# A change to a kernel

A Trainium2 kernel in raw Bass. Each change is traced through the code before it is run; then its result is given, and at the end why.

## The inputs

From the reference program:

~~~python
D_MODEL = 1024
BATCH = 1
SEQ = 256
DEPTH = 2
HEAD_DIM = 64
ROPE_DIM = HEAD_DIM // 4
ROPE_THETA = 500000.0
NORM_EPS = 1e-6
Q_BLOCK = 128
A_HEADS = D_MODEL // 128
A_WIDTH = A_HEADS * HEAD_DIM
A_PATTERNS = ((128, 1), (512, 4), (2048, 16))
B_WIDTH = D_MODEL - A_WIDTH
B_GROUP = 16
B_GROUPS = B_WIDTH // B_GROUP
B_STATE = 64
DT_MIN = 1e-3
DT_MAX = 1e-1
C_HEADS = D_MODEL // HEAD_DIM
C_NOPE = HEAD_DIM - ROPE_DIM
C_VDIM = HEAD_DIM
C_LATENT = D_MODEL // 4
IDX_HEADS = 8
IDX_DIM = 64
TOPK_MAX = 256
C_SPLITS = (C_HEADS * ROPE_DIM, C_HEADS * C_NOPE, C_LATENT, ROPE_DIM, IDX_HEADS * IDX_DIM, IDX_DIM)
C_IN = sum(C_SPLITS) + IDX_HEADS
FF_DENSE = ((8 * D_MODEL // 3 + 127) // 128) * 128
N_EXPERTS = 8
TOP_K_EXPERTS = 2
FF_EXPERT = 7 * D_MODEL // 2
kernel_name = 'hybrid_dilated_s5_dsa_moe_adaln'
~~~

The reference program's inputs, by name, type and shape:

~~~text
x: float32 [1, 256, 1024]
c: float32 [1, 1024]
w_ada: float32 [2, 1024, 6144]
b_ada: float32 [2, 6144]
g_mix: float32 [2, 1024]
g_ffn: float32 [2, 1024]
g_final: float32 [1024]
e_w_in: float32 [1, 1024, 2048]
e_w_out: float32 [1, 1024, 1024]
s5_a_re: float32 [1, 32, 64]
s5_a_im: float32 [1, 32, 64]
s5_log_dt: float32 [1, 32]
s5_b_re: float32 [1, 32, 64, 16]
s5_b_im: float32 [1, 32, 64, 16]
s5_c_re: float32 [1, 32, 16, 64]
s5_c_im: float32 [1, 32, 16, 64]
s5_d: float32 [1, 32, 16]
s5_w_glu: float32 [1, 512, 512]
s5_b_glu: float32 [1, 512]
ff_w_gate: float32 [1, 1024, 2816]
ff_w_up: float32 [1, 1024, 2816]
ff_w_down: float32 [1, 2816, 1024]
o_w_in: float32 [1, 1024, 1880]
o_w_out: float32 [1, 1024, 1024]
mla_g_kv: float32 [1, 256]
mla_w_uk: float32 [1, 256, 16, 48]
mla_w_uv: float32 [1, 256, 16, 64]
moe_w_router: float32 [1, 1024, 8]
moe_b_router: float32 [1, 8]
moe_w_gate: float32 [1, 8, 1024, 3584]
moe_w_up: float32 [1, 8, 1024, 3584]
moe_w_down: float32 [1, 8, 3584, 1024]
~~~

## The kernel

This version passes the check below. Parts that the changes do not touch are left out, as marked.

~~~python
import numpy as np
from contextlib import ExitStack
import concourse.bass as bass
from concourse import mybir
F32 = mybir.dt.float32
F32R = mybir.dt.float32r
U32 = mybir.dt.uint32
I32 = mybir.dt.int32
ALU = mybir.AluOpType
ACT = mybir.ActivationFunctionType
AX = mybir.AxisListType
P = 128
D = 1024
S = 256
NT = S // P
KD = D // P
# ... lines 17 to 30 left out
FF = 2816
FW = 512
FB = (FF + FW - 1) // FW
FL = FF - (FB - 1) * FW
# ... lines 35 to 40 left out
NCI = 4
NS0, NS1 = 5, 7
BROWS = 2 * 6 * KD
# ... lines 44 to 53 left out
C_ID, C_ONE, C_TRI = 0, P, 2 * P
# ... lines 55 to 96 left out
        self.eng, self.sem, self.n = eng, sem, 0
# ... lines 98 to 114 left out
def trunk(nc, A, out):
    ctx = ExitStack()
    with ctx:
        def sb(name, shape, dt=F32):
            return ctx.enter_context(nc.sbuf_tensor(name, shape, dt))
        def sem(name):
            return ctx.enter_context(nc.semaphore(name))
# ... lines 122 to 125 left out
        c_col = sb("c_col", [P, KD])
        g_col = sb("g_col", [P, 4, KD])
        bias_rows = sb("bias_rows", [P, P])
        mod_a = sb("mod_a", [P, 2, KD])
        mod_b = sb("mod_b", [P, 2, KD])
# ... lines 131 to 139 left out
        AT_UT, AT_ADA, AT_WIDE, AT_WORK = 0, KD * S, KD * S + 6 * D, KD * S + 6 * D + 2 * SLOT
# ... lines 141 to 145 left out
        ada = at("ada", AT_ADA, [P, 6 * D])
# ... lines 147 to 151 left out
        ps = [ctx.enter_context(nc.psum_tensor(f"ps{i}", [P, 512], F32)) for i in range(8)]
        ident = cst[:, C_ID:C_ID + P]
        ones = cst[:, C_ONE:C_ONE + P]
# ... lines 155 to 205 left out
        WI = Region(ada[:, 2 * 4 * S:2 * 4 * S + 2048], 2048)
# ... lines 207 to 235 left out
        f_ready = sem("f_ready")
        late_in = sem("late_in")
        fill = [sem(f"slot{i}_filled") for i in range(NS1)]
# ... lines 239 to 244 stand in the diff
        mod_summed = sem("mod_summed")
        mod_ready = sem("mod_ready")
        gate_ready = sem("gate_ready")
# ... lines 248 to 305 left out
        q_i = W1.take(NT, IH, HD)
        k_iw = W1.take(NT, 2 * HD + IH)
        selneg = W1.take(KW)
# ... lines 309 to 315 stand in the diff
        kT1 = WA1.take(8, S)
        v1 = WA1.take(NT, D)
        WX = Region(ada, 2 * 8 * S, 8 * S)
# ... lines 319 to 322 left out
        mid = W2.take(NT, FW)
# ... lines 324 to 348 left out
        rt = bias_rows[:, 0:NT * 48].rearrange("p (t i) -> p t i", t=NT)
        possel = W3.take(NT, E + 1)
        comb = W3.take(NT, E + 1)
        jobs = W3.take(3 * E)
        final_y = hn
        w_ada = A["w_ada"]
# ... lines 355 to 361 stand in the diff
        def push(slot, pieces, user):
            before = last[slot]
            fills[slot] += 16 * len(pieces)
            chunks = users["split"]
            users[user] += NCI if user == "split" else 1
            last[slot] = (user, users[user])
# ... lines 368 to 372 left out
        def item(srcs, k, n, user):
            s = n_item[0] % NS0
            n_item[0] += 1
# ... lines 376 to 384 stand in the diff
        HALVES = [(sec, half) for sec in (0, 1, 3, 4, 2, 5) for half in range(2)]
        for sec, half in HALVES[:4]:
            ada_item(0, sec, half)
        n_first = len(stream) + 1
        e_in = {i: e_in_item(i) for i in (3, 0, 1, 2)}
        glu_w = item(A["s5_w_glu"][0], 4, 512, "weights")
        for sec, half in HALVES[4:]:
            ada_item(0, sec, half)
        e_out = [item(A["e_w_out"][0, :, i * 512:(i + 1) * 512], KD, 512, "weights") for i in range(2)]
        def ff_pieces(kind, b, slot, n=FW):
            if kind in ("gate", "up"):
                return [(block_ap(slot, KD, n), kp(A["ff_w_" + kind][0])[:, :, bass.ds(b * FW, n)])]
            return [(block_ap(slot, n // P, D), kp(A["ff_w_down"][0, bass.ds(b * FW, n), :]))]
        FFK = ("gate", "down", "up")
        ff_slot = {k: (n_item[0] + j) % NS0 for k, j in (("gate", 0), ("up", 1), ("down", 3))}
        n_item[0] += 2
# ... lines 401 to 415 stand in the diff
        ff_last1 = {k: last[ff_slot[k]] for k in FFK}
        ff_chunks1 = users["split"]
        ff_chunk = {k: NCI * j for j, k in enumerate(FFK)}
        CB = 3 * NCI
        for k in FFK:
            fills[ff_slot[k]] += 16 * (FB - 1)
        users["split"] += CB * (FB - 1)
        for k in FFK:
            last[ff_slot[k]] = ("split", users["split"] - CB + ff_chunk[k] + NCI)
        stream.clear()
        ff_last = ff_static(("down",), FB - 1, FL)
        NQI, NCK, NQ0, NQ1 = IH * HD, LAT + ROPE + HD + IH, 256 + 2 * NOPE, 7 * NOPE
        o_w_in = kp(A["o_w_in"][0])
        def o_item(n, *cols):
# ... lines 430 to 435 left out
            return (n, push(s, pieces, "split"))
# ... lines 437 to 439 left out
        s = n_item[0] % NS0
        n_item[0] += 1
        uk_ap = slot_ap(s)[:, 0:2 * 768].rearrange("p (k n) -> p k n", k=2)
# ... lines 443 to 449 stand in the diff
        moe_last0 = list(last)
        moe_order = [(n_item[0] + j) % NS0 for j in range(NS0)]
        moe_c0 = users["split"]
        moe_fill0 = list(fills)
        moe_items = [("gate", 0), ("up", 0)]
        for b in range(1, MB):
            moe_items += [("gate", b), ("up", b), ("down", b - 1)]
        moe_items += [("down", MB - 1)]
# ... lines 458 to 461 left out
        moe_at = {it: i for i, it in enumerate(moe_items)}
        def ff_chunk_of(n):
            return lambda slot, c: (slot_ap(slot)[:, 2 * c * n:(2 * c + 2) * n], P)
        def ff_half_chunk(slot, c):
# ... lines 466 to 472 stand in the diff
        s5_dt = sem("s5_dt")
        s5_x = sem("s5_x")
        s5_mag = sem("s5_mag")
# ... lines 476 to 516 left out
        def _(sp):
            def load(entry):
                slot, pieces, before = entry
                if before is not None:
                    sp.wait_ge(used[before[0]], before[1])
                for dst, src in pieces:
                    sp.dma_start(dst, src).then_inc(fill[slot], 16)
            def small(name, src):
                at_, n = rows_at[name]
                sp.dma_start(vec_rows[at_:at_ + n, :], src.rearrange("o (k p) -> (o k) p", p=P)).then_inc(rows_in, 16)
# ... lines 527 to 530 left out
            sp.dma_start(bias_rows[0:BROWS, :], A["b_ada"].rearrange("l (k p) -> (l k) p", p=P)).then_inc(bias_in, 16)
            for e in static_before[:n_first]:
                load(e)
            sp.dma_start(cst[:, P:C_COS], A["consts"][:, P:C_COS]).then_inc(tables_in, 16)
            for e in static_before[n_first:]:
                load(e)
            def ff_load(k, b, n=FW):
                pieces = ff_pieces("down", b - 1, ff_slot[k]) if k == "down" else ff_pieces(k, b, ff_slot[k], n)
                for dst, src in pieces:
                    sp.dma_start(dst, src).then_inc(fill[ff_slot[k]], 16)
# ... lines 541 to 555 stand in the diff
                kind, b = moe_items[m]
                s = m % NS1
                if kind == "down":
                    src = A["moe_w_down"][0, bass.ds(e, 1), b * 512:(b + 1) * 512, :]
                    sp.dma_start(block_ap(s, 4, D), src.rearrange("e (k p) n -> p (e k) n", p=P)).then_inc(fill[s], 16)
                else:
                    src = A["moe_w_" + kind][0, bass.ds(e, 1), :, b * 512:(b + 1) * 512]
                    sp.dma_start(block_ap(s, KD, 512), src.rearrange("e (k p) n -> p (e k) n", p=P)).then_inc(fill[s], 16)
            for m in moe_order:
                sp.wait_ge(used[moe_last0[m][0]], moe_last0[m][1])
                moe_load(m, 0)
            sp.wait_ge(router_done, 1)
            for m in range(NS0, NS1):
                moe_load(m, 0)
            def moe_wait(m, e):
                sp.wait_ge(lo_ready, e * CE + (moe_c0 + NCI * (m - NS1 + 1)))
            with sp.Fori(0, E - 1) as e:
# ... lines 573 to 581 left out
            sp.wait_ge(tables_ready, 1)
            with sp.If(sp.value_load(job_tab[0:1, 2 * E:2 * E + 1], min_val=0, max_val=E) > 0):
                with sp.Fori(0, E) as e:
                    n_e = sp.value_load(job_tab[0:1, bass.ds(e, 1)], min_val=0, max_val=S)
                    with sp.If(n_e > OVER):
                        job = sp.value_load(job_tab[0:1, bass.ds(e + E, 1)], min_val=E, max_val=2 * E)
# ... lines 588 to 590 left out
            for t in range(NT):
                sp.wait_ge(y_final, t + 1)
                sp.dma_start(out_tok[:, t, :], final_y[:, t, :]).then_inc(out_stored, 16)
            sp.wait_ge(out_stored, 16 * NT)
        @block.gpsimd
        def _(pool):
# ... lines 597 to 601 left out
            def add(o, a, b):
# ... lines 603 to 610 left out
            with nc.allow_non_contiguous_dma(reason="small parameters"):
                pool.dma_start(w_r[:, :, :], A["moe_w_router"][0].rearrange("(k p) e -> p k e", p=P)).then_inc(late_in, 16)
                pool.dma_start(b_r[:, :], A["moe_b_router"].broadcast_to([P, E])).then_inc(late_in, 16)
# ... lines 614 to 625 left out
            nc.gpsimd.tensor_tensor(par(DEN), par(DEN), par(T2), ALU.add).then_inc(s5_den, 1)
            pool.wait_ge(cs_ready, 1)
            def power(n):
# ... lines 629 to 634 left out
                nc.gpsimd.tensor_scalar(powers[:, n + 1, 1, :], par(T2), 2.0, 0.0, ALU.mult, ALU.add).then_inc(powers_ready, 1)
# ... lines 636 to 661 left out
            pool.dma_start(gate_row[:, 0, :], A["g_final"].unsqueeze(0).broadcast_to([P, D])).then_inc(late_in, 16)
        @block.tensor
        def _(pe):
            mm = nc.tensor.matmul
            pending = [False]
            def release(w):
                if pending[0]:
                    w.then_inc(weights_used, int(pending[0]))
                    pending[0] = False
            def mm3(o, xh, xl, wh, wl, start, stop):
                mm(o, xh, wh, start=start, stop=False)
                mm(o, xh, wl, start=False, stop=False)
                return mm(o, xl, wh, start=False, stop=stop)
            def tr(o, i):
                n = i.shape[0]
                return nc.tensor.transpose(o, i, ident[0:n, 0:n])
            def s5_transposes():
                pe.wait_ge(s5_pads, 8)
                for i, bank in enumerate((5, 6, 7, 4)):
                    if i == 3:
                        pe.wait_ge(mod_ready, 1)
                    pad = (b_pad, c_pad)[i // 2]
                    for t in range(4):
                        w = tr(ps[bank][:, t * P:(t + 1) * P], pad[:, i % 2, t, :])
                    w.then_inc(s5_padT, 1)
            def matvec(i, bank):
                (ap, got), row = ada_items[i]
                arrived(got)
                for k in range(KD):
                    j = 32 * (k % 4)
                    w = mm(ps[bank][j:j + 32, :], c_col[:, k:k + 1].broadcast_to([P, 32]), ap[:, k, :],
                           start=k < 4, stop=False, tile_position=(0, j))
                    if k == 0:
                        release(w)
                for q in range(4):
                    j = 32 * q
                    w = mm(ps[bank][j:j + 32, q * P:(q + 1) * P], ident[0:BROWS, row + q:row + q + 1].broadcast_to([BROWS, 32]),
                           bias_rows[0:BROWS, :], start=False, stop=True, tile_position=(0, j))
                w.then_inc(ada_done, 1)
            def columns_of(i, part, bank, c):
                pe.wait_ge(part_ready, i + 1)
# ... lines 703 to 708 stand in the diff
            def norm(n, t, base=0):
                pe.wait_ge(hn_ready, NT * n + t + 1)
                for k in range(KD):
# ... lines 712 to 722 left out
            def arrived(got):
                pe.wait_ge(fill[got[0]], got[1])
            def scores_pair(n, qT_, kT_, pair, first=False):
                if not first:
                    pe.wait_ge(max_ready, n)
                for t in range(NT):
                    for i in range(2):
                        r = slice(HD * i, HD * i + HD)
                        w = mm(ps[i][:, KOFF[t]:KOFF[t] + KEYS[t]], qT_[r, pair, t * P:(t + 1) * P],
                               kT_[r, pair, 0:KEYS[t]], start=True, stop=True)
                        if t == 0 and i == 0:
                            release(w)
# ... lines 735 to 760 left out
            mm(ps[6][:, 0:G_S5], row_one, row_dt, start=True, stop=True).then_inc(dt_ready, 1)
# ... lines 762 to 773 left out
            columns_of(3, parts0[:, 3, :], 4, 12).then_inc(mod_summed, 1)
            pe.wait_ge(part_ready, 4)
            s5_transposes()
            pe.wait_ge(uT_ready, 8)
            def s_proj(c):
                ap, got = e_in[3]
# ... lines 780 to 786 left out
            def qkv(s):
                i, t, k = s // 16, (s % 16) // 8, s % 8
                ap, got = e_in[i]
# ... lines 790 to 862 left out
            def ada_step(i):
                part = parts_b[:, i % 2, :]
                if i < 4:
                    columns_of(4 + i, part, 7, 4 * i).then_inc(mod_summed, 1)
                else:
                    if i == 4:
                        pe.wait_ge(mod_ready, 2)
                    else:
                        pe.wait_ge(gate_ready, i - 4)
                    gate_of(4 + i, part, 7)
            def glu():
                pe.wait_ge(y_ready, 4)
                ap, got = glu_w
# ... lines 876 to 882 left out
            for pair in range(A_HEADS // 2):
# ... lines 884 to 888 left out
                else:
                    weigh_pair(a - 2, v_tok, pair - 1, 0)
                    ada_step(a - 2)
                for hh in (a, a + 1):
# ... lines 893 to 895 left out
                    else:
                        pe.wait_ge(part_ready, 4 + hh)
                    matvec(4 + hh, 6)
                    if hh == a and pair:
                        ada_step(a - 1)
            def e_out_part(n, t, ks):
                ap, got = e_out[n]
                arrived(got)
                for k in ks:
                    w = mm(ps[2 * n + t][:, :], catT[:, k, t * P:(t + 1) * P], ap[:, k, :], start=k == 4, stop=k == 3)
                    if k == ks[0]:
                        release(w)
                if 3 in ks:
                    w.then_inc(mix_out_done, 1)
            ada_step(A_HEADS - 2)
# ... lines 911 to 915 left out
            ada_step(A_HEADS - 1)
# ... lines 917 to 919 left out
            pe.wait_ge(gate_ready, 4)
            e_out_part(0, 0, (0, 1, 2, 3))
            e_out_part(1, 0, (0, 1, 2, 3))
            e_out_part(0, 1, (0, 1, 2, 3))
# ... lines 924 to 930 stand in the diff
                    for j, k in enumerate(ks):
                        w = mm3(o, xh(k, t), xl(k, t), rhs(w_hi, c, j), rhs(w_lo, c, j),
                                first and j == 0, final and j == len(ks) - 1)
# ... lines 934 to 942 left out
            def rows_of(q, bank, n, t, norm_n):
                for c in range(NCI):
                    pe.wait_ge(lo_ready, q + c + 1)
                    if c % 2 == 0:
                        pe.wait_ge(x_ready, 4 * (norm_n - 1) + 2 * t + c // 2 + 1)
                    for j in range(2):
# ... lines 949 to 954 stand in the diff
                for t in range(NT):
                    pe.wait_ge(mid_ready, u0 + t + 1)
                    for i in range(n // P):
                        w = tr(ps[2 + t][:, i * P:(i + 1) * P], mid[:, t, i * P:(i + 1) * P])
                    w.then_inc(midT_done, 1)
            def ff_down(q, u0, first):
                pe.wait_ge(midT_ready, u0 + 2)
                for c in range(NCI):
                    pe.wait_ge(lo_ready, q + c + 1)
                    for half in range(2):
                        a = half * 512
                        for t in range(NT):
                            w = mm3(ps[4 + 2 * t + half][:, :], mT_hi[:, t, c, :], mT_lo[:, t, c, :],
                                    w_hi[:, c, a:a + 512], w_lo[:, c, a:a + 512], first and c == 0, False)
                    w.then_inc(chunk_done, 1)
            def ff_down_last(q, u0):
                pe.wait_ge(midT_ready, u0 + 2)
                for c in range(NCI):
                    i, half = c // 2, c % 2
                    pe.wait_ge(lo_ready, q + c + 1)
# ... lines 975 to 978 left out
            def ff_block(i, first, n=FW):
                q = i * CB + ff_chunks1
                u0 = i * NT
                pe.wait_ge(silu_done, u0 + 2)
# ... lines 983 to 1014 stand in the diff
            o_rows(o_ck, (2, 3))
            o_rows(o_q[0], (4, 5))
            pe.wait_ge(ki_ready, 2)
# ... lines 1018 to 1028 left out
            def logits(pr):
# ... lines 1030 to 1033 left out
                for t in range(NT):
                    for i in range(2):
                        r = slice(HD * i, HD * i + HD)
                        w = mm(ps[2 + i][:, KOFF[t]:KOFF[t] + KEYS[t]], qiT[r, pr, t * P:(t + 1) * P], kiT[r, 0:KEYS[t]],
# ... lines 1038 to 1059 left out
            for i in range(4):
                t, half = i // 2, i % 2
                for k in range(2):
                    w = mm(ps[4 + i][:, 0:384], ckvT[:, k, t * P:(t + 1) * P], uk_ap[:, k, half * 384:(half + 1) * 384],
                           start=k == 0, stop=k == 1)
                    release(w)
# ... lines 1066 to 1068 left out
            for i in range(4):
                t, half = i // 2, i % 2
                for k in range(2):
                    w = mm(ps[i][:, :], ckvT[:, k, t * P:(t + 1) * P], uv_ap[:, k, half * 512:(half + 1) * 512],
# ... lines 1073 to 1077 left out
            for i, src in enumerate((q_tok, kcat)):
                for pr in range(8):
                    if i and pr % 2 == 0:
                        pe.wait_ge(qkT_ready, 4 + pr // 2 + 1)
                    for t in range(NT):
                        w = tr(ps[4 + pr // 2][:, (pr % 2) * S + t * P:(pr % 2) * S + (t + 1) * P],
                               src[:, t, 2 * pr:2 * pr + 2, :].rearrange("p h d -> p (h d)"))
                        release(w)
                    if pr % 2:
                        w.then_inc(qkT_done, 1)
            pe.wait_ge(v_ready, 4)
            pe.wait_ge(qkT_ready, 12)
# ... lines 1090 to 1118 stand in the diff
            def o_out_part(n, t):
                ap, got = o_out[n]
                arrived(got)
                for k in range(KD):
                    w = mm(ps[4 + 2 * n + t][:, :], ctxT[:, k, t * P:(t + 1) * P], ap[:, k, :], start=k == 0, stop=k == KD - 1)
                w.then_inc(mix_out_done, 1)
            def router(t):
                pe.wait_ge(uT_ready, 40 + KD * (t + 1))
                for k in range(KD):
                    w = mm(ps[4][:, t * E:(t + 1) * E], uT[:, k, t * P:(t + 1) * P], w_r[:, k, :],
                           start=k == 0, stop=k == KD - 1)
                    release(w)
                return w
            pe.wait_ge(gate_ready, 6)
# ... lines 1133 to 1144 left out
            mm(ps[5][:, 0:E], tri, member(0), start=True, stop=True)
            mm(ps[5][:, E:2 * E], tri, member(1), start=True, stop=False)
            mm(ps[5][:, E:2 * E], ones, member(0), start=False, stop=True)
            mm(ps[5][:, 2 * E:3 * E], ones, member(0), start=True, stop=False)
            mm(ps[5][:, 2 * E:3 * E], ones, member(1), start=False, stop=True).then_inc(pos_done, 1)
            def gather(g):
                pe.wait_ge(sel_ready, g + 1)
                for bank in range(2):
                    for k in range(4):
                        o = ps[6 + bank][:, k * P:(k + 1) * P]
                        d = slice((4 * bank + k) * P, (4 * bank + k + 1) * P)
# ... lines 1156 to 1164 left out
            def expert(job, g, gather_next):
# ... lines 1166 to 1178 left out
                def down(b, cs=range(NCI)):
                    pe.wait_ge(midT_ready, unit(b) + 1)
                    for c in cs:
                        pe.wait_ge(lo_ready, chunks("down", b) + (c + 1))
# ... lines 1183 to 1236 left out
        def _(act):
# ... lines 1238 to 1243 left out
            act.dma_start(ident, A["consts"][:, C_ID:C_ID + P]).then_inc(ident_in, 16)
# ... lines 1245 to 1254 left out
            fn(c_col[:, :], turned("c"), ACT.Silu).then_inc(c_ready, 1)
# ... lines 1256 to 1283 left out
            def s5_weights():
                for i, (dst, scale) in enumerate(((s5_bT[:, 0], 1.0), (s5_bT[:, 1], 1.0), (s5_cT[:, 0], 1.0),
                                                  (s5_cT[:, 1], -1.0), (s5_cT[:, 2], -1.0))):
                    bank = ps[(5, 6, 7, 7, 4)[i]]
                    act.wait_ge(s5_padT, (1, 2, 3, 3, 4)[i])
                    fn(dst, bank[:, :].rearrange("p (t q) -> p t q", t=4), ACT.Copy, scale=scale).then_inc(s5_wT_ready, 1)
            def part_out(i, part, bank, summed=0):
                act.wait_ge(ada_done, i + 1)
                if summed:
                    act.wait_ge(mod_summed, summed)
                fn(part, ps[bank][:, :], ACT.Copy).then_inc(part_ready, 1)
            def gate_out(row, half, bank, summed):
                act.wait_ge(mod_summed, summed)
                fn(gate_row[:, row, half * 512:(half + 1) * 512], ps[bank][:, :], ACT.Copy).then_inc(gate_ready, 1)
# ... lines 1298 to 1314 left out
            def norm_first_out():
                act.wait_ge(mod_ready, 1)
                for k in (0, 1, 4, 5):
                    act.wait_ge(hnT_done, k // 2 + 1)
                    fn(uT[:, k, :], ps[k // 2][:, (k % 2) * S:(k % 2 + 1) * S], ACT.Identity, scale=mod_a[:, 0, k:k + 1],
                       bias=mod_b[:, 0, k:k + 1]).then_inc(uT_ready, 1)
            def norm_out(n, t, base=0):
                m = n % 2
                act.wait_ge(mod_ready, n + 1)
                act.wait_ge(hnT_done, 4 * n + 2 * t + 1)
                for k in range(4):
                    fn(uT[:, k, t * P:(t + 1) * P], ps[base + 2 * t][:, k * P:(k + 1) * P], ACT.Identity,
                       scale=mod_a[:, m, k:k + 1], bias=mod_b[:, m, k:k + 1]).then_inc(uT_ready, 1)
# ... lines 1328 to 1338 left out
            def arrived(slot, value):
                act.wait_ge(fill[slot], value)
# ... lines 1341 to 1395 left out
            for pair in range(A_HEADS // 2):
# ... lines 1397 to 1409 left out
                part_out(4 + a, parts_b[:, 0, :], 6, a if a >= 2 else 0)
                if pair == 3:
                    gate_out(0, 1, 7, 7)
# ... lines 1413 to 1418 left out
            part_out(4 + A_HEADS - 1, parts_b[:, 1, :], 6, A_HEADS - 1)
            gate_out(1, 0, 7, 8)
            head_out(A_HEADS - 1, catT, A_HEADS // 2 - 1)
            gate_out(1, 1, 7, 9)
# ... lines 1423 to 1426 left out
            def silus(u0, w=FW):
                for t in range(NT):
                    fn(mid[:, t, 0:w], ps[t][:, 0:w], ACT.Silu).then_inc(silu_done, 1)
            def midT_high(u0, w=FW):
# ... lines 1431 to 1433 left out
            def ff_block(i, w=FW):
                q = i * CB + ff_chunks1
                v = lambda k: (ff_slot[k], i * 16 + (ff_fill1[k] + 16))
                item_high(q, *v("gate"), ff_chunk_of(w))
                midT_high(i * NT)
                item_high(q + NCI, *v("down"), moe_chunk)
                act.wait_ge(chunk_done, q + NCI)
                silus(i * NT + NT, w)
                item_high(q + 2 * NCI, *v("up"), ff_chunk_of(w))
            item_high(ff_first["gate"][2], *ff_first["gate"][:2], ff_chunk_of(FW))
            roots()
# ... lines 1445 to 1462 stand in the diff
            def o_high(it, chunks=range(NCI)):
                n, (slot, value, q) = it
                item_high(q, slot, value, ff_chunk_of(n), chunks)
# ... lines 1466 to 1515 left out
            for t in range(NT):
                act.wait_ge(kr_ready, t + 1)
                fn(kcat[:, t, :, 0:ROPE], kr_t[:, t, :].unsqueeze(1).broadcast_to([P, C_HEADS, ROPE]), ACT.Copy).then_inc(kr_set, 1)
# ... lines 1519 to 1532 left out
            exps(A_HEADS, True)
            exps(A_HEADS + 1, True)
            for pair in range(C_HEADS // 2):
# ... lines 1536 to 1545 stand in the diff
                    exps(n + 3, True)
                if pair:
                    head_out(n - 1, ctxT, pair - 1)
            head_out(A_HEADS + C_HEADS - 1, ctxT, C_HEADS // 2 - 1)
# ... lines 1550 to 1557 left out
            UF = FB * NT
            def slots_in(g):
                for i in range(2):
                    act.wait_ge(gather_done, g * 2 + (i + 1))
                    for k in range(4 * i, 4 * i + 4):
                        w = fn(x_e[:, k, :], ps[6 + i][:, (k % 4) * P:(k % 4 + 1) * P], ACT.Identity, scale=mod_a[:, 1, k:k + 1],
                               bias=mod_b[:, 1, k:k + 1])
# ... lines 1565 to 1569 left out
            def expert(job, g, gather_next):
                def convert(kind, b, cs=range(NCI)):
                    m = moe_at[kind, b]
                    item_high(job * CE + (moe_c0 + NCI * m), m % NS1,
                              job * (16 * PER) + (moe_fill0[m % NS1] + 16 * (m // NS1 + 1)), moe_chunk, cs)
                def silu_of(b):
                    act.wait_ge(chunk_done, job * CE + (moe_c0 + NCI * (moe_at["gate", b] + 1)))
# ... lines 1577 to 1603 left out
                if gather_next:
                    act.wait_ge(chunk_done, job * CE + (moe_c0 + NCI * (moe_at["up", MB - 1] + 1)))
                    slots_high(g + 1)
                convert("down", MB - 1, (2, 3))
# ... lines 1608 to 1613 left out
            with act.Fori(0, E) as e:
# ... lines 1615 to 1617 left out
            with act.If(n_over > 0):
                with act.Fori(0, E) as e:
# ... lines 1620 to 1629 left out
        def _(dve):
# ... lines 1631 to 1636 left out
            V.memset(row_one, 1.0)
            V.memset(eps[:, :], EPS).then_inc(eps_ready, 1)
            def columns(i, layer, summed, bank):
# ... lines 1640 to 1645 stand in the diff
                dve.wait_ge(hi_ready, q + 1)
                f = src.free_size()
                V.tensor_tensor(w_lo[0:n, c, 0:f], src, w_hi[0:n, c, 0:f].bitcast(F32), ALU.subtract).then_inc(lo_ready, 1)
            def item_low(q, slot, chunk, chunks=range(NCI)):
                for c in chunks:
                    low(q + c, c, *chunk(slot, c))
# ... lines 1652 to 1657 left out
            def norm_first_out():
                for k in (2, 3, 6, 7):
                    dve.wait_ge(hnT_done, k // 2 + 1)
                    V.tensor_scalar(uT[:, k, :], ps[k // 2][:, (k % 2) * S:(k % 2 + 1) * S], mod_a[:, 0, k:k + 1],
                                    mod_b[:, 0, k:k + 1], ALU.mult, ALU.add).then_inc(uT_ready, 1)
            def norm_out(n, t, base=0):
                m = n % 2
                dve.wait_ge(hnT_done, 4 * n + 2 * t + 2)
                for k in range(4, KD):
                    V.tensor_scalar(uT[:, k, t * P:(t + 1) * P], ps[base + 2 * t + 1][:, (k - 4) * P:(k - 3) * P],
                                    mod_a[:, m, k:k + 1], mod_b[:, m, k:k + 1], ALU.mult, ALU.add).then_inc(uT_ready, 1)
# ... lines 1669 to 1674 left out
            def rope(dst, src, t, n, sem_):
# ... lines 1676 to 1682 left out
                V.tensor_tensor(dst[:, :, HALF:ROPE], a, b, ALU.add).then_inc(sem_, 1)
# ... lines 1684 to 1709 left out
            def residual(t, gates, m, banks, base=None):
                dve.wait_ge(gate_ready, gates)
                for n in range(2):
# ... lines 1713 to 1717 left out
                    V.tensor_tensor(x, x, y, ALU.add).then_inc(h_ready, 1)
# ... lines 1719 to 1722 left out
            V.tensor_scalar(par(KK), par(ANG), 1 / (2 * np.pi), ROUND, ALU.mult, ALU.add).then_inc(s5_x, 1)
# ... lines 1724 to 1736 left out
            V.tensor_scalar(powers[:, 0, 0, :], par(CS), -2.0, 1.0, ALU.mult, ALU.add).then_inc(cs_ready, 1)
            dve.wait_ge(cs_ready, 1)
            def level(n):
# ... lines 1740 to 1749 left out
                if n == NLEV - 1:
                    columns(0, 0, 1, 4)
                    dve.wait_ge(mod_ready, 1)
# ... lines 1753 to 1812 left out
            def y_before_gelu(t):
                dve.wait_ge(y_part_done, 4 * t + 4)
                V.scalar_tensor_tensor(s5_y[:, t, :], s_inT[:, t, :], s5_d[:, t:t + 1], ps[7][:, (t % 2) * S:(t % 2 + 1) * S],
                                       ALU.mult, ALU.add).then_inc(y_pre, 1)
# ... lines 1817 to 1826 left out
            for pair in range(A_HEADS // 2):
# ... lines 1828 to 1833 left out
                for c in ((), (0, 1), (2, 3), ())[pair]:
                    t = hn.rearrange("p t d -> p (t d)")[:, c * S:(c + 1) * S]
                    dve.wait_ge(glu_exp, c + 1)
                    chained(V.tensor_scalar(t, t, 1.0, 3e38, ALU.add, ALU.min))
                    chained(V.reciprocal(t, t))
                    V.tensor_tensor(catT[:, 4 + c, :], t, s5_y[:, c, :], ALU.mult).then_inc(glu_ready, 1)
                if pair == 2:
                    columns(1, 0, 5, 7)
            item_low(ff_first["gate"][2], ff_first["gate"][0], ff_chunk_of(FW))
            for t in range(NT):
# ... lines 1844 to 1846 left out
                dve.wait_ge(mod_ready, 2)
                norm_split(1, t)
            item_low(ff_first["up"][2], ff_first["up"][0], ff_chunk_of(FW))
            def mids(u0, q, w=FW):
# ... lines 1851 to 1853 left out
                    V.tensor_tensor(mid[:, t, 0:w], mid[:, t, 0:w], ps[2 + t][:, 0:w], ALU.mult).then_inc(mid_ready, 1)
            def midT_low(u0, w=FW):
                for t in range(NT):
# ... lines 1857 to 1874 stand in the diff
            dve.wait_ge(chunk_done, ff_last["down"][2] + NCI)
            def o_low(it, chunks=range(NCI)):
                n, (slot, _, q) = it
                item_low(q, slot, ff_chunk_of(n), chunks)
# ... lines 1879 to 1901 left out
            def add_score(i):
                dve.wait_ge(relu_ready, i + 1)
                dve.wait_ge(ki_ready, 2)
                for t in range(NT):
# ... lines 1906 to 1909 left out
                    else:
                        w = V.scalar_tensor_tensor(score[:, c], sm[:, i % 2, c], wi, score[:, c], ALU.mult, ALU.add)
                w.then_inc(score_added, 1)
                dve.wait_ge(score_added, i + 1)
            o_low(o_qi)
            for t in range(NT):
                residual(t, 4, 1, (4 + 2 * t, 5 + 2 * t))
# ... lines 1917 to 1923 stand in the diff
            o_low(o_ck)
            q_index(0)
            o_low(o_q[0], (0,))
# ... lines 1927 to 1950 left out
            chained(V.tensor_tensor(score, score, cst[:, C_CB:C_CB + KW], ALU.add))
# ... lines 1952 to 1964 left out
            for pair in range(C_HEADS // 2):
                n = A_HEADS + 2 * pair
                weights_sum(n, True)
                weights_sum(n + 1, True)
# ... lines 1969 to 1976 stand in the diff
                norm_scale(3, t, 9 + t)
                dve.wait_ge(mod_ready, 4)
                norm_out(3, t)
            dve.wait_ge(router_done, 1)
            for t in range(NT):
                step(V.tensor_tensor(lg[:, t, :], ps[4][:, t * E:(t + 1) * E], b_r[:, :], ALU.add))
# ... lines 1983 to 1998 left out
            V.tensor_tensor(rt[:, :, 16:24], rt[:, :, 0:8], rt[:, :, 8:16], ALU.add).then_inc(member_ready, 1)
            dve.wait_ge(gap_exp, 1)
            chained(V.tensor_scalar(rt[:, :, 42:43], rt[:, :, 40:41], 1.0, None, ALU.add))
            chained(V.reciprocal(rt[:, :, 43:44], rt[:, :, 42:43]))
            chained(V.tensor_tensor(rt[:, :, 44:45], rt[:, :, 40:41], rt[:, :, 43:44], ALU.mult))
            for t in range(NT):
                chained(V.tensor_scalar(comb[:, t, 0:E], rt[:, t, 0:8], rt[:, t, 43:44], None, ALU.mult))
                chained(V.scalar_tensor_tensor(comb[:, t, 0:E], rt[:, t, 8:16], rt[:, t, 44:45], comb[:, t, 0:E], ALU.mult, ALU.add))
            dve.wait_ge(pos_done, 1)
            dve.wait_ge(member_ready, 1)
            for t in range(NT):
                chained(V.scalar_tensor_tensor(possel[:, t, 0:E], ps[5][:, t * E:(t + 1) * E], 1.0, rt[:, t, 16:24], ALU.add, ALU.mult))
            chained(V.tensor_scalar(possel[:, :, 0:E], possel[:, :, 0:E], -1.0, None, ALU.add))
# ... lines 2012 to 2040 left out
            def back(g, job):
# ... lines 2042 to 2044 left out
            def expert(job, e_next, g, gather_next):
# ... lines 2046 to 2048 left out
                def mids_of(b):
                    dve.wait_ge(chunk_done, job * CE + (moe_c0 + NCI * (moe_at["up", b] + 1)))
# ... lines 2051 to 2092 left out
            dve.wait_ge(gate_ready, 8)
# ... lines 2094 to 2103 left out
            def scattered(job, t, half, bank):
                dve.wait_ge(scatter_done, job * 4 + (2 * t + half + 1))
                y = h[:, t, half * 512:(half + 1) * 512]
                V.tensor_tensor(y, y, ps[bank][:, :], ALU.add).then_inc(scatter_added, 1)
# ... lines 2108 to 2165 left out
~~~

## The check

Each version is built for the chip and then run in the instruction-level simulator with its race detector on. The run must end, and the outputs must be finite and agree with the reference within bounds. A version can fail by a data race, a semaphore race, a deadlock, NaN or inf, wrong values, a read of memory that it has not written, or a refusal by the build. The simulator fills memory that was never written with NaN and refuses most reads of bytes that still belong to an earlier tile.

## Change 1, to the kernel above

~~~diff
--- before.py
+++ after.py
@@ -239,6 +239,7 @@
         weights_used = sem("weights_used")
         ada_done = sem("ada_done")
         part_ready = sem("part_ready")
+        gemv_steps, gemv_done = sem("gemv_steps"), sem("gemv_done")
         hi_ready, lo_ready, chunk_done = sem("hi_ready"), sem("lo_ready"), sem("chunk_done")
         dve_steps, act_steps, pool_steps = sem("dve_steps"), sem("act_steps"), sem("pool_steps")
         c_ready = sem("c_ready")
@@ -309,7 +310,7 @@
         kr_t = W1.take(NT, ROPE)
         score = W1.take(KW)
         top8 = W1.take(NT, 8)
-        parts1 = ada[:, 0:4 * 512].rearrange("p (i n) -> p i n", i=4)
+        parts1 = ada[:, 0:8 * 512].rearrange("p (i n) -> p i n", i=8)
         parts2 = q_tok.rearrange("p t h d -> p (t h d)")[:, 0:2 * 512].rearrange("p (i n) -> p i n", i=2)
         WA1 = Region(ada, 6 * D)
         qT1 = WA1.take(8, S)
@@ -355,7 +356,7 @@
         kp = lambda ap: ap.rearrange("(k p) n -> p k n", p=P)
         stream = []
         fills = [0] * NS1
-        users = {"weights": 0, "ada": 0, "split": 0}
+        users = {"weights": 0, "ada": 0, "gemv": 0, "split": 0}
         last = [None] * NS1
         def slot_ap(s):
             return ring[:, s, :] if s < NS0 else ring_more[:, s - NS0, :]
@@ -376,9 +377,9 @@
             got = push(s, [(block_ap(s, k, n), kp(srcs))], user)
             return (block_ap(s, k, n), got)
         ada_items = []
-        def ada_item(layer, sec, half):
+        def ada_item(layer, sec, half, user="ada"):
             a = sec * D + half * 512
-            got = item(w_ada[layer, :, a:a + 512], KD, 512, "ada")
+            got = item(w_ada[layer, :, a:a + 512], KD, 512, user)
             ada_items.append((got, (layer * 6 + sec) * KD + half * 4))
         def e_in_item(i):
             return item(A["e_w_in"][0, :, i * 512:(i + 1) * 512], KD, 512, "weights")
@@ -401,15 +402,16 @@
         def ff_static(kinds, b, n=FW):
             return {k: push(ff_slot[k], ff_pieces(k, b, ff_slot[k], n), "split") for k in kinds}
         ff_first = ff_static(("gate", "up"), 0)
-        ada_item(1, *HALVES[0])
+        HALVES1 = [(sec, half) for sec in range(6) for half in range(2)]
+        ada_item(1, *HALVES1[0], "gemv")
         n_item[0] += 1
-        ada_item(1, *HALVES[1])
+        ada_item(1, *HALVES1[1], "gemv")
         static_before = list(stream)
         stream.clear()
         n_then = n_item[0]
-        for (sec, half), back in zip(HALVES[2:4], (3, 1)):
+        for (sec, half), back in zip(HALVES1[2:8], (3, 1) * 3):
             n_item[0] = n_then - back
-            ada_item(1, sec, half)
+            ada_item(1, sec, half, "gemv")
         n_item[0] = n_then
         static_mid = list(stream)
         ff_fill1 = {k: fills[ff_slot[k]] for k in FFK}
@@ -443,7 +445,7 @@
         uv_ap = slot_ap(s)[:, 2 * 768:2 * 1792].rearrange("p (k n) -> p k n", k=2)
         ukv = push(s, [(uk_ap, A["mla_w_uk"][0].rearrange("(k p) a b -> p k (a b)", p=P)),
                        (uv_ap, A["mla_w_uv"][0].rearrange("(k p) a b -> p k (a b)", p=P))], "weights")
-        for sec, half in ((2, 0), (2, 1), (3, 0), (3, 1), (4, 0), (4, 1), (5, 0), (5, 1)):
+        for sec, half in HALVES1[8:]:
             ada_item(1, sec, half)
         o_out = [item(A["o_w_out"][0, :, i * 512:(i + 1) * 512], KD, 512, "weights") for i in range(2)]
         static_after = list(stream)
@@ -466,7 +468,7 @@
             return slot_ap(slot)[:, c * 512:(c + 1) * 512], P
         def moe_chunk(slot, c):
             return slot_ap(slot)[:, c * CHUNK:(c + 1) * CHUNK], P
-        used = {"weights": weights_used, "ada": ada_done, "split": lo_ready}
+        used = {"weights": weights_used, "ada": ada_done, "gemv": gemv_done, "split": lo_ready}
         block = ctx.enter_context(nc.Block())
         x_tok = A["x"].rearrange("o (t p) d -> p (o t) d", p=P)
         out_tok = out.rearrange("o (t p) d -> p (o t) d", p=P)
@@ -541,15 +543,13 @@
             for k in FFK:
                 sp.wait_ge(used[ff_last1[k][0]], ff_last1[k][1])
                 ff_load(k, 1)
-            for e in static_mid:
-                load(e)
-            with sp.Fori(0, FB - 3) as i:
+            mid_at = {(2 + i // 2, ("down", "up")[i % 2]): e for i, e in enumerate(static_mid)}
+            for b in range(2, FB):
                 for k in FFK:
-                    sp.wait_ge(lo_ready, i * CB + (ff_chunks1 + ff_chunk[k] + NCI))
-                    ff_load(k, i + 2)
-            for k in FFK:
-                sp.wait_ge(lo_ready, (FB - 3) * CB + (ff_chunks1 + ff_chunk[k] + NCI))
-                ff_load(k, FB - 1, FL)
+                    sp.wait_ge(lo_ready, (b - 2) * CB + (ff_chunks1 + ff_chunk[k] + NCI))
+                    ff_load(k, b, FW if b < FB - 1 else FL)
+                    if (b, k) in mid_at:
+                        load(mid_at[b, k])
             for e in static_after:
                 load(e)
             def moe_load(m, e):
@@ -703,6 +703,21 @@
                 for q in range(4):
                     w = mm(ps[bank][:, c + q:c + q + 1], part[:, q * P:(q + 1) * P], sel_col, start=True, stop=True)
                 return w
+            def gemv_columns(i, bank, c):
+                row = ada_items[i][1]
+                mm(ps[bank][:, c:c + 4], bias_rows[0:BROWS, :], ident[0:BROWS, row:row + 4], start=True, stop=False)
+                for q in range(4):
+                    w = mm(ps[bank][:, c + q:c + q + 1], parts1[:, i - 12, q * P:(q + 1) * P], ones[:, 0:1],
+                           start=False, stop=q == 3)
+                return w
+            def gemv_gate(i, bank):
+                pe.wait_ge(gemv_done, i - 11)
+                row = ada_items[i][1]
+                mm(ps[bank][:, :], ones, parts1[:, i - 12, :], start=True, stop=False)
+                for q in range(4):
+                    w = mm(ps[bank][:, q * P:(q + 1) * P], ident[0:BROWS, row + q:row + q + 1].broadcast_to([BROWS, P]),
+                           bias_rows[0:BROWS, :], start=False, stop=q == 3)
+                w.then_inc(mod_summed, 1)
             def gate_of(i, part, bank):
                 pe.wait_ge(part_ready, i + 1)
                 mm(ps[bank][:, :], sel_col.broadcast_to([P, P]), part, start=True, stop=True).then_inc(mod_summed, 1)
@@ -924,7 +939,6 @@
             norm(1, 0, 4)
             e_out_part(1, 1, (0, 1, 2, 3))
             pending[0] = 2
-            matvec(12, 2)
             def chunk_mm(q, c, outs, xh, xl, ks, rhs, n, first, final, signal=True):
                 pe.wait_ge(lo_ready, q + 1)
                 for t, o in enumerate(outs):
@@ -949,6 +963,8 @@
                         k = 2 * c + j
                         w = mm3(ps[bank][:, 0:n], xh(k, t), xl(k, t), halves(n)(w_hi, c, j), halves(n)(w_lo, c, j),
                                 k == 0, k == KD - 1)
+                        if k == 0:
+                            release(w)
                     if t == NT - 1:
                         w.then_inc(chunk_done, 1)
             def ff_T(u0, n=FW):
@@ -983,32 +999,30 @@
                 rows(q, (0, 1), n, (0, 1))
                 ff_T(u0)
                 rows(q, (0, 1), n, (2, 3))
-                if first:
-                    pe.wait_ge(part_ready, 14)
                 ff_down(q + NCI, u0, first)
                 rows(q + 2 * NCI, (2, 3), n, range(NCI))
             rows_of(ff_first["gate"][2], 0, FW, 0, 1)
             norm(1, 1, 4)
             rows_of(ff_first["gate"][2], 1, FW, 1, 1)
-            pe.wait_ge(part_ready, 13)
             rows(ff_first["up"][2], (2, 3), FW, range(NCI))
-            matvec(13, 6)
             ff_block(0, True)
             with pe.Fori(1, FB - 2) as i:
                 ff_block(i, False)
             ff_block(FB - 2, False, FL)
             pe.wait_ge(silu_done, FB * NT)
-            matvec(14, 0)
-            matvec(15, 1)
+            gemv_gate(16, 0)
+            gemv_gate(17, 1)
             ff_T((FB - 1) * NT, FL)
             ff_down_last(ff_last["down"][2], (FB - 1) * NT)
-            pe.wait_ge(part_ready, 16)
+            pe.wait_ge(gemv_done, 8)
             for i in range(4):
-                w = columns_of(12 + i, parts1[:, i, :], 2, 4 * i)
-            w.then_inc(mod_summed, 1)
+                gemv_columns(12 + i, 2, 4 * i)
+            gemv_columns(18, 2, 16)
+            gemv_columns(19, 2, 20).then_inc(mod_summed, 1)
             norm(2, 0, 4)
             norm(2, 1, 4)
             o_rows = lambda it, banks, chunks=range(NCI): rows(it[1][2], banks, it[0], chunks)
+            pe.wait_ge(gate_ready, 6)
             for t in range(NT):
                 rows_of(o_qi[1][2], t, NQI, t, 2)
             pe.wait_ge(mod_ready, 3)
@@ -1090,29 +1104,27 @@
             scores_pair(A_HEADS, qT1, kT1, 0, True)
             def ada_step(i):
                 part = parts2[:, i % 2, :]
-                if i in (0, 1, 6, 7):
-                    if i == 1:
-                        pe.wait_ge(gate_ready, 5)
-                    if i == 6:
-                        pe.wait_ge(mod_ready, 4)
-                    if i == 7:
-                        pe.wait_ge(gate_ready, 7)
-                    gate_of(16 + i, part, 7)
+                if i < 2:
+                    columns_of(12 + i, part, 7, 4 * i).then_inc(mod_summed, 1)
                 else:
                     if i == 2:
-                        pe.wait_ge(gate_ready, 6)
-                    columns_of(16 + i, part, 7, 4 * (i - 2)).then_inc(mod_summed, 1)
+                        pe.wait_ge(mod_ready, 4)
+                    else:
+                        pe.wait_ge(gate_ready, 7)
+                    gate_of(12 + i, part, 7)
             for pair in range(C_HEADS // 2):
                 n = A_HEADS + 2 * pair
-                if pair:
-                    pe.wait_ge(part_ready, 16 + pair)
-                matvec(16 + pair, 6)
+                if pair % 2 == 0:
+                    if pair:
+                        pe.wait_ge(part_ready, 12 + pair // 2)
+                    matvec(20 + pair // 2, 6)
                 if pair + 1 < C_HEADS // 2:
                     scores_pair(n + 2, qT1, kT1, pair + 1)
                 if pair:
                     weigh_pair(n - 2, v1, pair - 1, 4)
                 probsT(n)
-                ada_step(pair)
+                if pair % 2 == 0:
+                    ada_step(pair // 2)
                 probsT(n + 1)
             weigh_pair(A_HEADS + C_HEADS - 2, v1, C_HEADS // 2 - 1, 4)
             pe.wait_ge(cat_ready, 12)
@@ -1445,18 +1457,15 @@
             for t in range(NT):
                 act.wait_ge(h_ready, 2 * t + 2)
                 rms(h[:, t, :], hn[:, t, :], D, t)
-                if t:
-                    part_out(12, parts1[:, 0, :], 2)
                 norm_hi(1, t)
             item_high(ff_first["up"][2], *ff_first["up"][:2], ff_chunk_of(FW))
             act.wait_ge(chunk_done, NCI)
             silus(0)
-            part_out(13, parts1[:, 1, :], 6)
             with act.Fori(0, FB - 2) as i:
                 ff_block(i)
             ff_block(FB - 2, FL)
-            part_out(14, parts1[:, 2, :], 0)
-            part_out(15, parts1[:, 3, :], 1)
+            gate_out(0, 0, 0, 10)
+            gate_out(0, 1, 1, 11)
             midT_high((FB - 1) * NT, FL)
             item_high(ff_last["down"][2], *ff_last["down"][:2], ff_half_chunk)
             roots()
@@ -1536,10 +1545,11 @@
                 n = A_HEADS + 2 * pair
                 probs(n)
                 probs(n + 1)
-                part_out(16 + pair, parts2[:, pair % 2, :], 6, (0, 0, 11, 12, 13, 14, 15, 16)[pair])
+                if pair % 2 == 0:
+                    part_out(12 + pair // 2, parts2[:, pair // 2 % 2, :], 6, (0, 0, 13, 14)[pair // 2])
                 probsT_out(n)
-                if pair in (0, 1, 6, 7):
-                    gate_out(pair // 4, pair % 2, 7, (11, 12, 0, 0, 0, 0, 17, 18)[pair])
+                if pair in (4, 6):
+                    gate_out(1, pair // 2 - 2, 7, 13 + pair // 2)
                 probsT_out(n + 1)
                 if pair + 1 < C_HEADS // 2:
                     exps(n + 2, True)
@@ -1640,6 +1650,8 @@
                 dve.wait_ge(mod_summed, summed)
                 m = ps[bank][:, 0:2 * KD].rearrange("p (a k) -> p a k", a=2)
                 step(V.tensor_copy(mod_b[:, i, :], m[:, 0, :]))
+                if (i, layer) == (0, 1):
+                    step(V.tensor_copy(mod_b[:, 1, :], ps[bank][:, 2 * KD:3 * KD]))
                 V.scalar_tensor_tensor(mod_a[:, i, :], m[:, 1, :], 1.0, g_col[:, 2 * i + layer, :], ALU.add,
                                        ALU.mult).then_inc(mod_ready, 1)
             def low(q, c, src, n=P):
@@ -1857,18 +1869,40 @@
                     dve.wait_ge(midT_hi_ready, u0 + t + 1)
                     V.tensor_tensor(mT_lo[:, t, 0:w // P, :], ps[2 + t][:, 0:w].rearrange("p (i t) -> p i t", t=P),
                                     mT_hi[:, t, 0:w // P, :].bitcast(F32), ALU.subtract).then_inc(midT_ready, 1)
-            def ff_block(i, w=FW):
+            def gemv(i, k):
+                (ap, got), _ = ada_items[i]
+                acc = parts1[:, i - 12, :]
+                if k == 0:
+                    dve.wait_ge(fill[got[0]], got[1])
+                    w = V.tensor_scalar(acc, ap[:, 0, :], c_col[:, 0:1], None, ALU.mult)
+                else:
+                    dve.wait_ge(gemv_steps, (i - 12) * (KD - 1) + k)
+                    w = V.scalar_tensor_tensor(acc, ap[:, k, :], c_col[:, k:k + 1], acc, ALU.mult, ALU.add)
+                if k == KD - 1:
+                    w.then_inc(gemv_done, 1)
+                else:
+                    w.then_inc(gemv_steps, 1)
+            def ff_block(i, w=FW, gemvs=True):
                 q = i * CB + ff_chunks1
-                item_low(q, ff_slot["gate"], ff_chunk_of(w), (0, 1))
+                a = 12 + 2 * i
+                def split(kind, c, *steps):
+                    item_low(q + FFK.index(kind) * NCI, ff_slot[kind], moe_chunk if kind == "down" else ff_chunk_of(w), (c,))
+                    if gemvs:
+                        for s in steps:
+                            gemv(*s)
+                split("gate", 0, (a, 0))
+                split("gate", 1, (a, 1))
                 mids(i * NT, q)
-                item_low(q, ff_slot["gate"], ff_chunk_of(w), (2, 3))
+                split("gate", 2, (a, 2))
+                split("gate", 3, (a, 3))
                 midT_low(i * NT)
-                item_low(q + NCI, ff_slot["down"], moe_chunk)
-                item_low(q + 2 * NCI, ff_slot["up"], ff_chunk_of(w))
-            ff_block(0)
-            with dve.Fori(1, FB - 2) as i:
+                for c in range(NCI):
+                    split("down", c, (a, 4 + c))
+                for c in range(NCI):
+                    split("up", c, (a + 1, 2 * c), (a + 1, 2 * c + 1))
+            for i in range(FB - 2):
                 ff_block(i)
-            ff_block(FB - 2, FL)
+            ff_block(FB - 2, FL, False)
             mids((FB - 1) * NT, ff_last["down"][2], FL)
             midT_low((FB - 1) * NT, FL)
             item_low(ff_last["down"][2], ff_last["down"][0], ff_half_chunk)
@@ -1917,7 +1951,7 @@
             for t in range(NT):
                 dve.wait_ge(h_ready, 4 + 2 * t + 2)
                 norm_scale(2, t, 5 + t)
-            columns(0, 1, 10, 2)
+            columns(0, 1, 12, 2)
             dve.wait_ge(mod_ready, 3)
             for t in range(NT):
                 norm_split(2, t)
@@ -1969,8 +2003,10 @@
                 if pair + 1 < C_HEADS // 2:
                     mask_max(n + 2, selneg)
                     mask_max(n + 3, selneg)
-                if pair == 6:
-                    columns(1, 1, 16, 7)
+                if pair == 3:
+                    dve.wait_ge(mod_summed, 14)
+                    V.scalar_tensor_tensor(mod_a[:, 1, :], ps[7][:, 0:KD], 1.0, g_col[:, 3, :], ALU.add,
+                                           ALU.mult).then_inc(mod_ready, 1)
             for t in range(NT):
                 residual(t, 6, 0, (4 + t, 6 + t), 4)
                 dve.wait_ge(h_ready, 8 + 2 * t + 2)
~~~

### Trace

1. Hunks in order.
 - Semaphores `gemv_steps` and `gemv_done` are added.
 - `parts1` grows from `ada[0:2048]` to `ada[0:4096]`.
 - User "gemv" is added to `users` and `used`.
 - `HALVES1` orders layer 1 by section: items 12 to 19 are gemv, 20 to 23 stay ada. `static_mid` holds six entries.
 - SP unrolls the FF loads and interleaves the mid entries.
 - PE gains `gemv_columns` and `gemv_gate`, loses matvec(12..15), and gets `release` in `rows_of`. Its layer-1 `ada_step` has four steps, on even pairs.
 - ACT drops part_out 12 to 15, adds two `gate_out`, and renumbers the rest.
 - DVE `columns` also copies `mod_b[:,1]`. `gemv` is interleaved in an unrolled `ff_block`. `mod_a[:,1]` is written at pair 3.

2. Slots. Before the FF there are 4+4+1+8+2 = 19 items, so the base is 19. gate is slot 4, up slot 0, item 12 slot 1, down slot 2, item 13 slot 3, and `n_then` = 24. Backs 3 and 1 give slots 1 and 3, three times each. The gemv slots therefore never meet the FF slots, and `ff_fill1` and `ff_last1` are undisturbed.

3. Can SP and DVE block each other? FB = 6, FL = 256. `mid_at` holds (2,down)=14, (2,up)=15, (3,down)=16, (3,up)=17, (4,down)=18, (4,up)=19.
 - Item 14 waits `gemv_done` 1. DVE reaches that at `split("down", 3, (12, 7))` of block 0, and the preceding `ff_load` already waited for that chunk's `lo_ready`.
 - Item 15 waits 2, met at the end of block 0. Neither count needs a later load.
 - Block 1 gate data is loaded before item 14, and `gemv(14,0)` needs only item 14.
 - The last trip, block 3, uses 18 and 19, both loaded during b=4. Block 4 passes `gemvs=False`, and b=5 loads gate and up with FL.
 The chain advances in every trip.

4. `gemv_steps`: each item increments it for k=0..6, seven times. The wait `(i-12)*7+k` is 1 for item 12 k=1, and 49+7=56 for item 19 k=7. Each waits for exactly the previous write of `acc`. `gemv_done` totals 8. Operands are a [P,512] SBUF slice, a [P,1] scalar and `acc`, all starting at partition 0, so the quadrant warning does not apply. `c_col` is new to DVE; ACT wrote it long before, and the layer-0 matvecs only read it.

5. Does the reduction give the same numbers? `acc[p,n]` = sum over k of w[kP+p,n]·c. In `gemv_columns` the lhsT is a `parts1` block and the rhs is `ones[:,0:1]`, which sums the partitions into column c+q. The bias matmul places `bias_rows[row+q, p]` in columns c..c+3, with BROWS = 96 and row at most 92. It starts the group, and the four others accumulate. A later group's start clears written-bits across bank 2; the Trainium skill (PSUM) says data stays, and no finished column is added to again. `gemv_gate` starts over all 512 columns and then adds bias slices. Only the last slice has stop, and that page says `last_mm` has no effect.

6. Is `ones` loaded for PE by then? It lies in `cst[:, P:C_COS]`, whose DMA goes out after the first entries. No PE wait on `tables_in` is printed; the DMA is issued before the rest of `static_before`, far ahead. This stays slightly open.

7. The wider `parts1`: who else holds `ada[2048:4096]`? `WI` covers exactly that in layer 0, and `WX` begins at 8*S = 2048, so it overlaps too; its writes wait for PE transposes later than `gemv_columns`. `kT1` takes 2048:4096 after the o-phase transposes, later on PE than `gemv_columns`. Before block 0, DVE's residual has followed `mix_out_done`, so PE's layer-0 reads are finished. WI's other uses are not printed.

8. Released weights. `pending[0] = 2` used to go out on matvec(12); now it goes out on the last k=0 matmul of `rows_of(gate, t=0)`. Item 13 in slot 3 follows e_out[1] and waits for that. Could that cycle? The matmul needs gate in slot 4, whose previous user is an ada item and which is pushed before item 13. It also needs `x_ready`, which needs no load queued behind item 13. The cycle is absent. The increment sits on k=0, while `chunk_done` is on odd k.

9. Removed waits.
 - `part_ready` 13 protected bank 2 from matvec(12). Its remaining reader, residual t=0, precedes the `x_ready` that `rows_of` waits on.
 - `part_ready` 14 guarded bank 6. The norm(1,1) readers of bank 6 come before `x_ready` for t=1.
 - Banks 0 and 1 are read by the new `gate_out`; `pe.wait_ge(gate_ready, 6)` stands before `rows_of(o_qi)`.

10. `mod_summed`: layer 0 gives 1+4+4 = 9. gemv_gate gives 10 and 11, matching `gate_out(...,10)` and `(…,11)`. The column group gives 12, matching `columns(0, 1, 12, 2)`. ada_step 0..3 give 13..16. DVE waits 14 at pair 3; gate_out at pairs 4 and 6 waits 15 and 16. `gate_ready` runs 5, 6, 7, 8, and PE's wait of 7 at step 3 fits.

11. `ada_done` and parts: matvec(20..23) produce 13..16, and part_out(12..15) wait 13..16. PE waits `part_ready` 13, 14, 15 at pairs 2, 4, 6 before reusing bank 6. `parts2` halves are reused behind `mod_summed` 13 and 14. The mixture of ada_items index 20+ and part index 12+ is consistent.

12. Sections: 12,13 shift; 14,15 scale; 16,17 gate; 18,19 second shift, at columns 16:24, which is 2*KD:3*KD. DVE copies them to `mod_b[:,1]` before `mod_ready` 3, and PE overwrites bank 2 (o_ck) only after that wait. Scale 20,21 goes to bank 7 columns 0:8, with g_col index 2·1+1 = 3. PE's next write of bank 7, ada_step(2), waits `mod_ready` 4. DVE at pair 3 needs only PE's pair-2 step, so the order is free of a cycle. Layer-0 norm readers of mod row 1 finished before the FF.

13. `gate_row` row 0 is rewritten after ACT waited `h_ready`, so the mixer residual has read it. Row 1 is rewritten at pair 4, well after the layer-0 FF residual. Bank 7 for o_out follows `cat_ready`, which ACT raises after its pair-6 read.

14. Weighing: counts, slots, sections and banks all agree. The riskiest new access is DVE's write of `parts1` into `ada[2048:4096]`. The closure is the residual behind `mix_out_done` on one side and the writes of `WX` and `kT1` behind later PE transposes on the other; omitted users of WI, and the arrival of `ones`, carry the remaining doubt. The forecast is a pass.

Verdict before the run: it passes the check (chance of passing: 82 in 100).

### Result

The version passed the check. It also gave the right result on a Trainium2 chip.

## Why change 1 passed

A near version deadlocked:

~~~text
DeadlockException: Deadlock detected!
simulate(): machine quiescent with 44 timeline(s) still parked — deadlock:
  core 0 I-115: parked on SemWait { wait: SyncWait { sync_type: semaphore, id: 123, ant_name: Some("weights_used"), wait_mode: sem_ge_imm, wait_value: Some(7), wait_reg: None }, receive_overhead_ns: 0 }
  core 0 I-1528: parked on SemWait { wait: SyncWait { sync_type: semaphore, id: 129, ant_name: Some("lo_ready"), wait_mode: sem_ge_imm, wait_value: Some(9), wait_reg: None }, receive_overhead_ns: 29 }
~~~

From that version to this one:

~~~diff
--- before.py
+++ after.py
@@ -709,5 +709,5 @@
                 for q in range(4):
                     w = mm(ps[bank][:, c + q:c + q + 1], parts1[:, i - 12, q * P:(q + 1) * P], ones[:, 0:1],
-                           start=False, stop=True)
+                           start=False, stop=q == 3)
                 return w
             def gemv_gate(i, bank):
@@ -717,5 +717,5 @@
                 for q in range(4):
                     w = mm(ps[bank][:, q * P:(q + 1) * P], ident[0:BROWS, row + q:row + q + 1].broadcast_to([BROWS, P]),
-                           bias_rows[0:BROWS, :], start=False, stop=True)
+                           bias_rows[0:BROWS, :], start=False, stop=q == 3)
                 w.then_inc(mod_summed, 1)
             def gate_of(i, part, bank):
@@ -964,4 +964,6 @@
                         w = mm3(ps[bank][:, 0:n], xh(k, t), xl(k, t), halves(n)(w_hi, c, j), halves(n)(w_lo, c, j),
                                 k == 0, k == KD - 1)
+                        if k == 0:
+                            release(w)
                     if t == NT - 1:
                         w.then_inc(chunk_done, 1)
~~~

The easiest break was removing `matvec(12, 2)`. It followed `pending[0] = 2` and carried the release of both e_out slots. Layer 0 uses `weights` for four e_in items, `glu_w` and two e_out items, seven in all. Item 13 refills slot 3, last used by `e_out[1]`, so SP must see `weights_used` reach 7. The two owed increments now ride on the last k = 0 matmul of `rows_of(ff_first["gate"][2], 0, FW, 0, 1)`, through `if k == 0: release(w)`. That call needs nothing queued behind item 13: its gate data sits in slot 4, pushed earlier, after an ada item.

The near version lacked those two lines, so the count stopped at 5. The message shows I-115 parked on `weights_used` 7, the wait SP places before item 13. I-1528, parked on `lo_ready` 9, is likely PE in `ff_block(0, True)`: static gate and up give 8 splits, and the ninth needs block 1's gate data, which SP loads only after item 13.

The other differing lines only move `stop`, which the Trainium skill (PSUM) says has no effect on hardware. The deciding rule comes from the code: a slot is refilled only when its last user's count has been signalled, so deferred increments need a carrier that does not depend on that refill.

The trace in hindsight. The forecast was right. Step 8 decided it: it found the owed release, its new carrier, slot 3 after `e_out[1]`, and the missing cycle. It did not count the total of 7. Recounting confirms item 12 in slot 1 and item 13 in slot 3, 56 `gemv_steps`, 8 `gemv_done`, and `mod_summed` 9 after layer 0 and 16 at the end. Step 6 (arrival of `ones`), step 7 (other users of `WI`, the wait inside `residual`), step 9 (the residual's bank reads) and step 12 (no other bank 7 write before `ada_step(2)`) rested partly on left-out lines. The pass with the race detector on, and the right result on the chip, leave no failure there in the runs made.

To carry over. When a change removes an instruction that follows a deferred release such as `pending[0] = 2`, find which later instruction now carries the increments, and check that it does not depend on a load queued behind the wait they satisfy.
